# A change to a kernel

A Trainium2 kernel in raw Bass. Each change is traced through the code before it is run; then its result is given, and at the end why.

## The inputs

From the reference program:

~~~python
D_MODEL = 1024
BATCH = 1
SEQ = 512
DEPTH = 1
D_CONV = D_MODEL
CONV_K = 3
HEAD_DIM = 64
N_HEADS = D_MODEL // HEAD_DIM
N_KV_HEADS = 4
GROUP = N_HEADS // N_KV_HEADS
D_ATTN = N_HEADS * HEAD_DIM
D_KV = N_KV_HEADS * HEAD_DIM
WINDOW = 128
BLOCK = 128
ROPE_THETA = 10000.0
D_FF = 2816
N_MOD = 9
EPS = 1e-6
ADA_INIT = 0.5
NEG_INF = -1e30
IN_SPLITS = [D_CONV, D_CONV, D_CONV, D_ATTN, D_KV, D_KV, D_MODEL, D_MODEL]
IN_OFFSETS = [int(o) for o in np.cumsum(IN_SPLITS)[:-1]]
D_IN = int(sum(IN_SPLITS))
MEM_LEN = 256
MIX_WIDTH = D_MODEL
HGRN_WIDTH = MIX_WIDTH // 2
MLSTM_WIDTH = MIX_WIDTH - HGRN_WIDTH
HGRN_HEADS = 4
HGRN_HEAD_DIM = HGRN_WIDTH // HGRN_HEADS
MLSTM_HEADS = 4
MLSTM_HEAD_DIM = MLSTM_WIDTH // MLSTM_HEADS
CONV_WIDTH = 5
XATTN_HEADS = 4
XATTN_HEAD_DIM = D_MODEL // XATTN_HEADS
D_FF_2 = 4 * D_MODEL
CHUNK = 64
NORM_EPS = 1e-6
MLSTM_FGATE_BIAS = 3.0
D_IN_2 = 5 * HGRN_WIDTH + 4 * MLSTM_WIDTH + 4 * MLSTM_HEADS
_drawn_inputs = setup_inputs
def setup_inputs(seed=0):
    out = dict(first_inputs(seed))
    for name, value in second_inputs(seed + 1).items():
        if name != "x":
            out[name + "_2"] = value
    return out
def setup_inputs(seed=0):
    import zlib
    import numpy as np
    out = dict(_drawn_inputs(seed))
    spreads = {}
    factors = {'g_ffn1': 5.853,
     'sinks': 8.0,
     'g_ffn2': 6.203,
     'norm_xattn_2': 8.0,
     'norm_mem_2': 7.83,
     'hgrn_norm_2': 2.776,
     'mlstm_conv_b_2': 8.0,
     'mlstm_norm_2': 3.161,
     'norm_mlp_2': 6.451}
    for name, (base, spread) in spreads.items():
        noise = np.random.default_rng([zlib.crc32(name.encode()), seed]).standard_normal(out[name].shape)
        drawn = base * np.exp(spread * noise) if base else spread * noise
        out[name] = __import__('jax').numpy.asarray(drawn.astype(out[name].dtype))
    for name, factor in factors.items():
        out[name] = (out[name] * factor).astype(out[name].dtype)
    return out
~~~

## The kernel

This version passes the check below. Parts that the changes do not touch are left out, as marked.

~~~python
from contextlib import ExitStack
import numpy as np
import concourse.bass as bass
from concourse import mybir
ALU = mybir.AluOpType
ACT = mybir.ActivationFunctionType
AX_X = mybir.AxisListType.X
F32 = mybir.dt.float32
F32R = mybir.dt.float32r
U8 = mybir.dt.uint8
P = 128
S = 512
D = 1024
DC = D // P
NB = S // P
EPS = 1e-6
N_MOD = 9
N_ADA = N_MOD * DC
FF = 2816
FF_PARTS = (8, 8, 6)
# ... lines 21 to 25 left out
LEVELS = 7
# ... lines 27 to 31 left out
XATTN_SCALE = (D // NH2) ** -0.5
MLSTM_SCALE = P ** -0.5
V_FFN_LEN = 2 * (FF // P) + len(FF_PARTS) * DC
V_MIX = V_FFN_LEN
# ... lines 36 to 38 left out
V_WO = V_AP + 16
V_FFN = (0, V_WO + DC)
V_GATE = V_FFN[1] + V_FFN_LEN
V_HG = V_GATE + 1
V_ML = V_HG + 5 * NH2
V_WO2 = V_ML + 4 * NH2
V_XK = V_WO2 + DC
V_XV = V_XK + DC
V_XQ = V_XV + DC
# ... lines 48 to 68 stand in the diff
J_Y, J_O, J_M = 22, 30, 38
J_Y2, J_XO, J_MLP = 68, 76, 84
N_FFN1, N_MIX, N_FFN2, N_FINAL, N_MIX2, N_MEM, N_XATTN, N_MLP, N_OUT = range(9)
def columns(*names):
    at, where = 0, {}
    for name, n in names:
        where[name] = at
        at += n
    return where, at
VEC, N_VEC = columns(("c", DC), ("b_ada", N_ADA), ("gain", 9 * DC), ("conv_w", 3 * DC), ("b_in", 36), ("b_gate", 2),
                     ("lb", 8), ("hgrn_g", NH2), ("mconv_w", 5 * DC), ("mconv_b", DC), ("mlstm_g", NH2),
                     ("sinks", N_Q))
CON, N_CON = columns(("ident", P), ("ones", P), ("rot", P), ("tri", 2 * P), ("win", 2 * P), ("sel", 8 * P))
SUM, NEG_MAX, SINK, DEN, RDEN, ROW_MAX = range(6)
def build(nc, x_in, mem_in, vec_in, con_in, rope_in, mask_in, w8_in, w6_in, out):
    with ExitStack() as ctx:
        def sb(name, shape, dt=F32):
            return ctx.enter_context(nc.sbuf_tensor(name, shape, dt))
        def sem(name):
            return ctx.enter_context(nc.semaphore(name))
        bank = [ctx.enter_context(nc.psum_tensor(f"bank{i}", [P, S], F32)) for i in range(8)]
        raw = [sb(f"raw{i}", [P, DC * P]) for i in range(4)]
        whi = [sb(f"whi{i}", [P, DC * P], F32R) for i in range(2)]
        wlo = [sb(f"wlo{i}", [P, DC * P], F32R) for i in range(2)]
        xT = sb("xT", [P, DC, S])
        hhi = sb("hhi", [P, DC, S], F32R)
        hlo = sb("hlo", [P, DC, S], F32R)
        ghi = sb("ghi", [P, DC, S], F32R)
        glo = sb("glo", [P, DC, S], F32R)
        mem_hi = hhi[:, 4:8, :].rearrange("p c (a t) -> p (c a) t", t=MEM)
        mem_lo = hlo[:, 4:8, :].rearrange("p c (a t) -> p (c a) t", t=MEM)
        vec = sb("vec", [P, N_VEC])
        con = sb("con", [P, N_CON])
        level_mask = sb("level_mask", [P, 2 * LEVELS, P], U8)
# ... lines 103 to 108 stand in the diff
        lbs = sb("lbs", [P, 2, 8])
        lbt = sb("lbt", [P, 3, 8])
        neg_sink = sb("neg_sink", [P, N_Q])
        stat = sb("stat", [P, 2, 6, 4])
        acol = sb("acol", [P, 2, NB, 8])
        square = [sb(f"square{i}", [P, S]) for i in range(2)]
        square_sum = sb("square_sum", [P, S])
        rstd = sb("rstd", [P, S])
        normed = [sb(f"normed{i}", [P, S]) for i in range(2)]
        gate_in = [sb(f"gate_in{i}", [P, S]) for i in range(2)]
        opnd = [sb(f"opnd{i}", [P, S]) for i in range(2)]
        WORK = 16100
        work = sb("work", [P, WORK])
        at = [0]
        def place(*shape):
            n = int(np.prod(shape))
# ... lines 125 to 127 left out
            return a.rearrange("p (a b) -> p a b", b=shape[1]) if len(shape) == 2 else a
# ... lines 129 to 138 left out
        mask_f32 = qT[:, 0:4, :].rearrange("p a b -> p (a b)")[:, 0:2 * LEVELS * P]
        mask_f32 = mask_f32.rearrange("p (a b) -> p a b", b=P)
# ... lines 141 to 161 left out
        xv = place(2, D)
# ... lines 163 to 166 left out
        ident = con[:, CON["ident"]:CON["ident"] + P]
        ones = con[:, CON["ones"]:CON["ones"] + P]
        rot = con[:, CON["rot"]:CON["rot"] + P]
        tri = con[:, CON["tri"]:CON["tri"] + 2 * P].rearrange("p (a b) -> p a b", b=P)
        win = con[:, CON["win"]:CON["win"] + 2 * P]
        sel = con[:, CON["sel"]:CON["sel"] + 8 * P].rearrange("p (a b) -> p a b", b=P)
        def vcol(name, i=0, rows=P):
            return vec[0:rows, VEC[name] + i:VEC[name] + i + 1]
        def mod(kind, c):
            return mods[:, kind * DC + c:kind * DC + c + 1]
# ... lines 177 to 183 stand in the diff
        landed = [sem(f"landed{i}") for i in range(4)]
        w_hi = sem("w_hi")
# ... lines 186 to 191 stand in the diff
        setup_a = sem("setup_a")
        mods_done = sem("mods_done")
        sq_done, sq_added, sum_done = sem("sq_done"), sem("sq_added"), sem("sum_done")
        rstd_ln, rstd_done = sem("rstd_ln"), sem("rstd_done")
        normed_done, h_hi, h_ready = sem("normed_done"), sem("h_hi"), sem("h_ready")
        op_src, op_hi, op_ready = sem("op_src"), sem("op_hi"), sem("op_ready")
        rot_done, rope_mul, rope_done = sem("rot_done"), sem("rope_mul"), sem("rope_done")
        vT_done, vtok_done = sem("vT_done"), sem("vtok_done")
        conv_step, pad_done = sem("conv_step"), sem("pad_done")
        score_done, masked, row_max, neg_max = sem("score_done"), sem("masked"), sem("row_max"), sem("neg_max")
        sink_sum, exp_done, den_done, rden_done = sem("sink_sum"), sem("exp_done"), sem("den_done"), sem("rden_done")
        prob_done, turned, turned_out = sem("prob_done"), sem("turned"), sem("turned_out")
        pv_done, pv_out = sem("pv_done"), sem("pv_out")
        gated = sem("gated")
        gate_chain, acol_done = sem("gate_chain"), sem("acol_done")
        sig_done, fk_done = sem("sig_done"), sem("fk_done")
        lev_done, lev_taken, decay = sem("lev_done"), sem("lev_taken"), sem("decay")
        o2_done, hsq_done, hsum_done, hln_done, hrs_done, hnorm_t = (
            sem("o2_done"), sem("hsq_done"), sem("hsum_done"), sem("hln_done"), sem("hrs_done"), sem("hnorm_t"))
        tap_done, qk_done, bc_done, bc_out = sem("tap_done"), sem("qk_done"), sem("bc_done"), sem("bc_out")
        pair_done, d_arg, d_exp, s_mul, s_done = sem("pair_done"), sem("d_arg"), sem("d_exp"), sem("s_mul"), sem("s_done")
        nd_done, abs_done, ml_step = sem("nd_done"), sem("abs_done"), sem("ml_step")
        relu_done = sem("relu_done")
        out_v, stored = sem("out_v"), sem("stored")
# ... lines 216 to 243 left out
        def s_range(dr, b):
            if dr == 0:
                return b * P, S, sum(S - i * P for i in range(b))
            return 0, (b + 1) * P, sum((i + 1) * P for i in range(b))
        def unit_groups():
            out = []
            for h in range(NH2):
                nxt = range(V_HG + 5 * (h + 1), V_HG + 5 * (h + 2)) if h + 1 < NH2 else range(V_ML, V_ML + 4)
                out.append(("hg", h, list(nxt)))
            for h in range(NH2):
                out.append(("ml", h, list(range(V_ML + 4 * (h + 1), V_ML + 4 * (h + 2))) if h + 1 < NH2 else []))
            return out
        ITEM_SLOTS = [range(0, 4), range(4, 7), range(7, 10), range(10, 14), range(14, ITEMS)]
# ... lines 257 to 278 stand in the diff
                u0, u1 = raw_of(v0), raw_of(v0 + 2 * kc)
                for u in range(u0, u0 + 8):
                    load_at(u, u)
                with sp.Fori(1, kc // 2) as i:
# ... lines 283 to 289 stand in the diff
                for c in range(DC):
                    load_at(u1 + c, u1 + c if kc == DC else c, kc)
            def run(v0, v1, w0, kc=DC):
                for k in range(4):
                    load_at(raw_of(v0 + k), w0 + k, kc)
                if v1 - v0 >= 8:
                    with sp.Fori(1, (v1 - v0) // 4) as i:
                        for k in range(4):
                            sp.wait_ge(w_split, v0 + k - 3 + 4 * i)
                            load(raw_of(v0 + k), w0 + k + 4 * i, kc)
                for k in range((v1 - v0) // 4 * 4, v1 - v0):
                    load_at(raw_of(v0 + k), w0 + k, kc)
            down2 = V_FFN[1] + 60
            row0 = raw_of(V_MIX) - DC
            run(V_MIX, down2, row0)
            run(down2, V_GATE, DC, FF_PARTS[2])
            run(V_GATE, V_END, row0 + down2 - V_MIX)
            sp.wait_ge(stored, 16 * DC)
# ... lines 308 to 314 stand in the diff
                    pool.wait_ge(op_ready, J_Y2 + DC)
                    pool.dma_start(memT, mem_in).then_inc(mem_landed, 16)
                for c in range(1, DC):
                    pool.wait_ge(sq_done, DC * n + c + 1)
                    if c > 1:
                        pool.wait_ge(sq_added, (DC - 1) * n + c - 1)
                    nc.gpsimd.tensor_tensor(square_sum[:, 0:w], square_sum[:, 0:w], square[c % 2][:, 0:w],
                                            ALU.add).then_inc(sq_added, 1)
        @block.scalar
        def _(act):
            nxt = [0]
            def split(v, dv=0, u=None, du=0):
                kc = chunks_of(v)
                u = raw_of(v) if u is None else u
                act.wait_ge(landed[u % 4], 16 * (u // 4 + 1) + 16 * du)
                if v >= 2 or not isinstance(dv, int):
                    act.wait_ge(unit_done, v - 1 + 4 * dv)
                nc.scalar.activation(whi[v % 2][:, 0:kc * P], raw[u % 4][:, 0:kc * P], ACT.Copy).then_inc(w_hi, 1)
# ... lines 333 to 336 left out
            def norm_stats(n):
                w = width(n)
                for c in range(DC):
# ... lines 340 to 344 left out
                    dst = square_sum if c == 0 else square[c % 2]
                    nc.scalar.activation(dst[:, 0:w], norm_src(n, c), ACT.Square).then_inc(sq_done, 1)
# ... lines 347 to 349 left out
                nc.scalar.activation(rstd[:, 0:w], bank[4][:, 0:w], ACT.Ln, bias=eps_col[:, 0:1],
                                     scale=1.0 / D).then_inc(rstd_ln, 1)
# ... lines 352 to 369 left out
            def swiglu(f):
                base, j0 = V_FFN[f], J_FFN[f]
                for part, kc in enumerate(FF_PARTS):
                    v0, j1 = base + 24 * part, j0 + 8 * part
                    def body(i, last):
                        ru = 2 if f == 0 else 1
                        for k in range(2):
                            v = v0 + 2 * k
                            split(v + 1, i, raw_of(v + 1), ru * i)
                            act.wait_ge(unit_done, v + 1 + 4 * i)
                            nc.scalar.activation(gate_in[k][:], bank[0][:], ACT.Silu).then_inc(evac[0], 1)
                            if k == 0:
                                split(v + 2, i, raw_of(v + 2), ru * i)
                            elif not last:
                                split(v0, i + 1, raw_of(v0), ru * (i + 1))
                            else:
                                split(v + 2 + 4 * i)
                            act.wait_ge(evac[1], (v + 1) // 2 + 1 + 2 * i)
                            if isinstance(i, int):
# ... lines 389 to 395 stand in the diff
                        body(i, False)
                    body(kc // 2 - 1, True)
# ... lines 398 to 404 stand in the diff
            norm_stats(N_FFN1)
            split(0)
            norm_hi(N_FFN1)
            swiglu(0)
            norm_stats(N_MIX)
            norm_hi(N_MIX)
            for j in range(10):
                v = V_MIX + j
                split_next(v)
# ... lines 414 to 433 left out
            def step_turned(i, dst, kbs):
# ... lines 435 to 437 left out
                for kb in kbs:
                    ins = nc.scalar.activation(dst[:, kb, :], bank[4 + kb][:], ACT.Copy)
# ... lines 440 to 456 left out
            def gate_unit(v, base):
                c, k = divmod(v - base, 2)
# ... lines 459 to 510 left out
            def group_unit(v):
                split_next(v)
                if v < V_ML:
                    h, k = divmod(v - V_HG, 5)
                    s = hg[h % 2]
                    col = (0, 4, 8, 12, 16)[k] + h
# ... lines 517 to 521 left out
                    if k == 0:
                        evacuate(v, s["q"], ACT.Silu, bias=b_in(col))
                    elif k in (1, 2):
                        nc.scalar.activation(s[f"f{k - 1}"], bank[v % 2][:], ACT.Sigmoid,
                                             bias=b_in(col)).then_inc(sig_done, 1)
                        evacuate(v, s[f"k{k - 1}"], ACT.Sigmoid, bias=neg_b_in[:, col:col + 1], scale=-1.0)
                    elif k == 3:
                        if h > 0:
                            act.wait_ge(vT_done, 2 + h)
                        evacuate(v, gate_in[0][:], ACT.Identity, bias=b_in(col))
                    else:
                        evacuate(v, s["g"], ACT.Silu, bias=b_in(col))
                else:
                    h, k = divmod(v - V_ML, 4)
                    s = ml[h % 2]
                    col = 20 + 4 * k + h
                    act.wait_ge(unit_done, v + 1)
                    if h == 0 and k == 0:
                        act.wait_ge(pad_done, 3)
                    if h >= 2 and k == 0:
                        act.wait_ge(op_ready, J_Y2 + 4 + h - 1)
                    if k < 2:
                        evacuate(v, s["qk"[k]][:, 2:2 + S], ACT.Identity, bias=b_in(col))
                    elif k == 2:
                        act.wait_ge(vT_done, 2 + NH2 + h)
                        evacuate(v, gate_in[0][:], ACT.Identity, bias=b_in(col))
                    else:
                        evacuate(v, s["o"], ACT.Sigmoid, bias=b_in(col))
            def head_norm(h, src):
                nc.scalar.activation(square[0][:], src, ACT.Square).then_inc(hsq_done, 1)
                act.wait_ge(hsum_done, h + 1)
# ... lines 553 to 559 left out
            for kind, h, units in unit_groups():
# ... lines 561 to 567 left out
                for k in range(4):
                    act.wait_ge(bc_done, 4 * h + k + 1)
                    dst, func = (neg_m[k], ACT.Copy) if k < 2 else (em[k - 2], ACT.Exp)
                    if h > 0 and k == 0:
                        act.wait_ge(ml_step, ML_STEPS * h)
                    nc.scalar.activation(dst, bank[5][:], func).then_inc(bc_out, 1)
# ... lines 574 to 622 left out
            def mlp(i, last):
                for c in range(DC):
                    v = V_MLP + c
                    split(v + 1, 4 * i, raw_of(v + 1), 4 * i)
# ... lines 627 to 630 left out
                for c in range(DC):
                    v = V_MLP + DC + c
                    if c < DC - 1 or not last:
                        split(v + 1, 4 * i, raw_of(v + 1), 4 * i)
            with act.Fori(0, MLP_PARTS - 1) as i:
# ... lines 636 to 642 left out
        def _(dve):
            nxt = [0]
            def split(v, dv=0):
                kc = chunks_of(v)
                u = raw_of(v)
                dve.wait_ge(w_hi, v + 1 + 4 * dv)
                nc.vector.tensor_tensor(wlo[v % 2][:, 0:kc * P], raw[u % 4][:, 0:kc * P],
                                        whi[v % 2][:, 0:kc * P].bitcast(F32), ALU.subtract).then_inc(w_split, 1)
# ... lines 651 to 654 left out
            def stt(out_ap, in0, scalar, in1, op0, op1):
                return nc.vector.scalar_tensor_tensor(out=out_ap, in0=in0, scalar=scalar, in1=in1, op0=op0, op1=op1)
            def norm(n):
                w = width(n)
                dve.wait_ge(rstd_done, n + 1)
                def rest(c):
                    dve.wait_ge(h_hi, H_AT[n] + c + 1)
                    hi, lo = h_out(n, c)
                    stt(lo, normed[c % 2][:, 0:w], shift(n, c), hi.bitcast(F32), ALU.add,
                        ALU.subtract).then_inc(h_ready, 1)
                for c in range(DC):
                    if n in H_AT:
# ... lines 667 to 670 left out
                        dst = normed[c % 2][:, 0:w]
                    else:
                        dst = xT[:, c, :]
                    stt(dst, norm_src(n, c), gscale[:, n * DC + c:n * DC + c + 1], rstd[:, 0:w], ALU.mult,
# ... lines 675 to 678 left out
            def operand_lo(j, c, src=None, bufs=None):
                hi, lo = bufs or (ghi, glo)
                dve.wait_ge(op_hi, j + 1)
                nc.vector.tensor_tensor(lo[:, c, :], opnd[j % 2][:] if src is None else src,
                                        hi[:, c, :].bitcast(F32), ALU.subtract).then_inc(op_ready, 1)
            def residual(v, c, scale=None, dv=0):
                dve.wait_ge(unit_done, v + 1 + 4 * dv)
                if scale is None:
                    ins = nc.vector.tensor_tensor(xT[:, c, :], bank[v % 2][:], xT[:, c, :], ALU.add)
# ... lines 688 to 693 stand in the diff
                    v0, j1 = base + 24 * part, j0 + 8 * part
                    def body(i, last):
# ... lines 696 to 701 stand in the diff
                                split(v0, i + 1)
                            else:
                                split(v + 2 + 4 * i)
                            dve.wait_ge(evac[0], v // 2 + 1 + 2 * i)
                            dve.wait_ge(unit_done, v + 2 + 4 * i)
                            if j >= 2 or not isinstance(i, int) or i > 0:
                                dve.wait_ge(op_ready, j - 1 + 2 * i)
                            nc.vector.tensor_tensor(opnd[k][:], bank[1][:], gate_in[k][:], ALU.mult).then_inc(evac[1], 1)
                            dve.wait_ge(op_hi, j + 1 + 2 * i)
                            if isinstance(i, int):
                                g = slice(2 * i + k, 2 * i + k + 1)
                            else:
# ... lines 714 to 727 stand in the diff
                        dve.wait_ge(mods_done, 5)
                    v = v0 + 2 * kc
                    for c in range(DC):
                        split(v + c + 1)
                        residual(v + c, c, mod(2 if f == 0 else 8, c))
# ... lines 733 to 740 stand in the diff
            nc.vector.tensor_scalar(neg_sink[:], vec[:, VEC["sinks"]:VEC["sinks"] + N_Q], -1.0, None,
                                    ALU.mult).then_inc(setup_v, 1)
            dve.wait_ge(setup_a, 1)
            nc.vector.reciprocal(lbt[:, 2, :], lbt[:, 1, :]).then_inc(setup_v, 1)
            dve.wait_ge(setup_v, 3)
            nc.vector.tensor_tensor(lbt[:, 0, :], lbt[:, 1, :], lbt[:, 2, :], ALU.mult).then_inc(setup_v, 1)
            dve.wait_ge(setup_v, 4)
            nc.vector.tensor_tensor(lbs[:, 0, :], lbt[:, 0, :], lbt[:, 0, :], ALU.subtract).then_inc(setup_v, 1)
            dve.wait_ge(setup_v, 5)
# ... lines 750 to 774 stand in the diff
            dve.wait_ge(rope_in_s, 16)
            for j in range(10):
                v = V_MIX + j
                split_next(v)
                ra, rb = rope_a[:, 0:2, :].rearrange("p a b -> p (a b)"), rope_b[:, 0:2, :].rearrange("p a b -> p (a b)")
                dve.wait_ge(evac[v % 2], v // 2 + 1)
                if j > 0:
                    dve.wait_ge(rope_done, j)
                nc.vector.tensor_tensor(ra, gate_in[j % 2][:], rope[:, 0, :], ALU.mult).then_inc(rope_mul, 1)
# ... lines 784 to 786 left out
                dst = qT[:, j, :] if j < DC else kT[:, j - DC, :]
                nc.vector.tensor_tensor(dst, ra, rb, ALU.add).then_inc(rope_done, 1)
# ... lines 789 to 793 left out
            def softmax_first(i, S_, lo, sink, scale):
# ... lines 795 to 800 left out
                for a in range(2):
                    src = bank[2 + a][:].rearrange("p (h k) -> p h k", k=2 * P)[:, :, lo:]
                    dst = S_[p][:, 2 * a:2 * a + 2, lo:]
                    if sink:
                        mask = win[:, lo:].unsqueeze(1).to_broadcast([P, 2, 2 * P - lo])
                        stt(dst, src, scale, mask, ALU.mult, ALU.add).then_inc(masked, 1)
                    else:
                        nc.vector.tensor_scalar(dst, src, scale, None, ALU.mult).then_inc(masked, 1)
# ... lines 809 to 811 left out
                if sink:
                    g = i // 4
                    stt(stat[:, p, NEG_MAX, :], stat[:, p, ROW_MAX, :], -1.0, neg_sink[:, 4 * g:4 * g + 4], ALU.mult,
                        ALU.min).then_inc(neg_max, 1)
                    dve.wait_ge(neg_max, i + 1)
                    nc.vector.tensor_tensor(stat[:, p, SINK, :], stat[:, p, NEG_MAX, :],
                                            vec[:, VEC["sinks"] + 4 * g:VEC["sinks"] + 4 * g + 4],
                                            ALU.add).then_inc(sink_sum, 1)
# ... lines 820 to 822 left out
            def softmax_last(i, S_, lo, sink):
# ... lines 824 to 826 left out
                if sink:
                    nc.vector.tensor_tensor(stat[:, p, DEN, :], den, stat[:, p, SINK, :], ALU.add).then_inc(den_done, 1)
# ... lines 829 to 842 left out
            def conv_unit(v):
# ... lines 844 to 846 left out
                if k == 1:
# ... lines 848 to 851 left out
                    for tap in range(3):
# ... lines 853 to 856 left out
                        else:
                            dve.wait_ge(conv_step, 3 * c + tap)
                            ins = stt(conv_out, src, w, conv_out, ALU.mult, ALU.add)
# ... lines 860 to 866 left out
            def gate_unit(v, base):
                c, k = divmod(v - base, 2)
                split_next(v)
                if k == 1:
                    dve.wait_ge(evac[(v - 1) % 2], (v - 1) // 2 + 1)
                    dve.wait_ge(unit_done, v + 1)
                    if base == V_CP:
                        nc.vector.tensor_tensor(merged[:, c, :], bank[v % 2][:], gate_in[c % 2][:],
                                                ALU.mult).then_inc(evac[v % 2], 1)
                    else:
# ... lines 877 to 879 left out
                        nc.vector.tensor_tensor(merged[:, c, :], merged[:, c, :], conv_out, ALU.add).then_inc(gated, 1)
# ... lines 881 to 907 left out
            for dr in range(2):
                for t in "qk":
                    for cols in (slice(0, 2), slice(S + 2, S + 4)):
                        ins = nc.vector.memset(ml[dr][t][:, cols], 0.0)
            ins.then_inc(pad_done, 1)
# ... lines 913 to 920 left out
            link(stt(R["lf"], R["z"], 0.0, R["t"], ALU.min, ALU.subtract))
            for dr in range(2):
                rev = (lambda t: t) if dr == 0 else (lambda t: t[:, ::-1])
                a_row = R["a"] if dr == 0 else R["z"]
                link(nc.vector.tensor_tensor_scan(rev(R[f"cum{dr}"]), rev(R["lf"]), rev(R["lf"]), 0.0, ALU.add, ALU.bypass))
# ... lines 926 to 928 left out
                link(stt(gate_rows[64 + 32 * dr:72 + 32 * dr, :], R["t"], -1.0, R[f"cum{dr}"], ALU.mult, ALU.subtract))
            def group_unit(v):
                split_next(v)
                if v < V_ML:
                    h, k = divmod(v - V_HG, 5)
                    s = hg[h % 2]
                    if k in (1, 2):
                        d = k - 1
                        col = 4 * d + h
                        dve.wait_ge(sig_done, 2 * h + d + 1)
                        nc.vector.tensor_scalar(s[f"f{d}"], s[f"f{d}"], lbs[:, 1, col:col + 1], lbs[:, 0, col:col + 1],
                                                ALU.mult, ALU.add).then_inc(fk_done, 1)
                        dve.wait_ge(evac[v % 2], v // 2 + 1)
                        nc.vector.tensor_scalar(s[f"k{d}"], s[f"k{d}"], lbs[:, 1, col:col + 1], None,
# ... lines 943 to 951 left out
            def head_out(h, src, gname, gate):
                dve.wait_ge(hrs_done, h + 1)
                stt(normed[0][:], src, vcol(gname, h % NH2), rstd[:], ALU.mult, ALU.mult).then_inc(hnorm_t, 1)
# ... lines 955 to 970 left out
            def hg_items(h, zs):
                s = hg[h % 2]
                for z in zs:
# ... lines 974 to 981 left out
                    elif z <= 2 * LEVELS:
                        m, dr = divmod(z - 1, 2)
                        dve.wait_ge(lev_taken, ITEMS * h + z)
                        nc.vector.copy_predicated(diag, level_mask[:, 2 * m + dr, :].unsqueeze(1).to_broadcast([P, NB, P]),
# ... lines 986 to 1007 left out
            for kind, h, units in unit_groups():
                units = list(units)
                if kind == "hg":
# ... lines 1011 to 1014 left out
                    nc.vector.tensor_tensor(normed[1][:], s["k0"], s["k1"], ALU.add).then_inc(decay, 1)
# ... lines 1016 to 1030 left out
                for k, t in enumerate("qk"):
# ... lines 1032 to 1037 left out
                    for tap in range(5):
# ... lines 1039 to 1042 left out
                        else:
                            dve.wait_ge(tap_done, 10 * h + 5 * k + tap)
                            ins = stt(dmat[k], src, w, dmat[k], ALU.mult, ALU.add)
                        ins.then_inc(tap_done, 1)
                def arg(y):
# ... lines 1048 to 1051 left out
                    nc.vector.tensor_scalar(dmat[dr][:, t0:t1], neg_m[dr][:, t0:t1], acol[:, dr, b, 4 * dr + h:4 * dr + h + 1],
                                            0.0, ALU.add, ALU.min).then_inc(d_arg, 1)
# ... lines 1054 to 1060 left out
                for y in range(2 * NB):
# ... lines 1062 to 1067 left out
                    stt(sT[dr][:, at_:at_ + t1 - t0], bank[2 + b % 2][:, t0:t1], MLSTM_SCALE, dmat[dr][:, t0:t1],
# ... lines 1069 to 1085 left out
                step(nc.vector.tensor_tensor(ml_h[0], ml_h[0], ml_h[1], ALU.add))
# ... lines 1087 to 1135 left out
            with dve.Fori(0, MLP_PARTS - 1) as i:
# ... lines 1137 to 1140 left out
        def _(pe):
            def unit(v, src, dv=0, n=S, first=None, rows=None):
                kc = chunks_of(v)
                hi, lo = src
                pe.wait_ge(w_split, v + 1 + 4 * dv)
                if v >= 2 or not isinstance(dv, int):
                    pe.wait_ge(evac[v % 2], v // 2 + 2 * dv)
                wh, wl = whi[v % 2], wlo[v % 2]
                outs = ((bank[v % 2], 0),) if rows is None else rows
                for dst, off in outs:
                    m = P if rows is None else 8
                    for c in range(kc):
                        if first is not None:
                            pe.wait_ge(first[0], first[1] + c + 1)
                        ws = slice(c * P + off, c * P + off + m)
                        nc.tensor.matmul(dst[0:m, 0:n], wh[:, ws], hi[:, c, :], start=c == 0, stop=False)
                        nc.tensor.matmul(dst[0:m, 0:n], wh[:, ws], lo[:, c, :], start=False, stop=False)
# ... lines 1158 to 1169 stand in the diff
                nc.tensor.matmul(bank[4][:, 0:w], ones, square_sum[:, 0:w], start=True, stop=True).then_inc(sum_done, 1)
            def swiglu(f):
                base, j0 = V_FFN[f], J_FFN[f]
                n = (N_FFN1, N_FFN2)[f]
                for part, kc in enumerate(FF_PARTS):
                    v0, j1, a0 = base + 24 * part, j0 + 8 * part, ADA_PART[part]
                    def body(i, first=None):
# ... lines 1177 to 1201 stand in the diff
            def rotate(j):
                v = V_MIX + j
                pe.wait_ge(evac[v % 2], v // 2 + 1)
                if j >= 2:
                    pe.wait_ge(rope_mul, 2 * (j - 1))
                nc.tensor.matmul(bank[2 + j % 2][:], rot, gate_in[j % 2][:], start=True, stop=True).then_inc(rot_done, 1)
            def turn_values(src, dst, nblk):
                for b in range(nblk):
                    ins = nc.tensor.transpose(dst[:, b * P:(b + 1) * P], src[:, b * P:(b + 1) * P], ident)
# ... lines 1211 to 1334 left out
            def head_sum(h):
# ... lines 1336 to 1338 left out
                nc.tensor.matmul(bank[4][:], ones, square[0][:], start=True, stop=True).then_inc(hsum_done, 1)
            for kind, h, units in unit_groups():
# ... lines 1341 to 1382 left out
                for dr in range(2):
                    order = range(NB) if dr == 0 else range(NB - 1, -1, -1)
                    for which in range(2):
                        dst = bank[(6, 7)[dr]] if which == 0 else bank[(5, 3)[dr]]
                        for k, b in enumerate(order):
                            t0, t1, at_ = s_range(dr, b)
                            lhs = s["v"][:, b * P:(b + 1) * P] if which == 0 else ones
                            ins = nc.tensor.matmul(dst[:, t0:t1], lhs, sT[dr][:, at_:at_ + t1 - t0], start=k == 0,
# ... lines 1391 to 1442 left out
            with pe.Fori(1, MLP_PARTS) as i:
                mlp(i, None)
            norm_sum(N_OUT)
def constants():
    con = np.zeros((P, N_CON), np.float32)
    i = np.arange(P)
    con[i, CON["ident"] + i] = 1
    con[:, CON["ones"]:CON["ones"] + P] = 1
    for half in (0, HD):
        k = half + np.arange(HD // 2)
        con[k + HD // 2, CON["rot"] + k] = -1
        con[k, CON["rot"] + k + HD // 2] = 1
    con[:, CON["tri"]:CON["tri"] + P] = i[:, None] <= i[None, :]
    con[:, CON["tri"] + P:CON["tri"] + 2 * P] = i[:, None] >= i[None, :]
    diff = P + i[:, None] - np.arange(2 * P)[None, :]
    con[:, CON["win"]:CON["win"] + 2 * P] = np.where((diff >= 0) & (diff < P), 0, -1e30)
    for base in (0, 32, 64, 96):
        for r in range(8):
            con[base + r, CON["sel"] + r * P:CON["sel"] + (r + 1) * P] = 1
# ... lines 1462 to 1470 left out
    return con, np.ascontiguousarray(rope, dtype=np.float32), mask
def tiles(w):
    k, n = w.shape
    return w.reshape(k // P, P, n // P, P).transpose(2, 1, 0, 3).reshape(n // P, P, k)
def feature_major(x):
    t, d = x.shape
    return np.ascontiguousarray(x.reshape(t, d // P, P).transpose(2, 1, 0))
def in_turn(*units):
    return np.stack(units, axis=1).reshape(-1, *units[0].shape[1:])
def pack(a):
    heads = np.array([[4 * (2 * m + half) + j for half in range(2)] for m in range(2) for j in range(4)]).ravel()
    order = (heads[:, None] * HD + np.arange(HD)).ravel()
    def swiglu(w_gu, w_down):
        gu = in_turn(tiles(w_gu[:, :FF]), tiles(w_gu[:, FF:]))
        out, at = [], 0
        for kc in FF_PARTS:
            out.append((gu[2 * at:2 * (at + kc)], tiles(w_down[at * P:(at + kc) * P])))
# ... lines 1488 to 1498 stand in the diff
    w8 += [tiles(q[:, order]), tiles(k), tiles(v), in_turn(tiles(c), tiles(u), tiles(b)),
           in_turn(tiles(zc), tiles(a["w_conv_proj"][0])), in_turn(tiles(za), tiles(a["w_attn_proj"][0][order])),
           tiles(a["w_out"][0])]
    for gu, down in swiglu(a["w2_gu"][0], a["w2_down"][0]):
        w8.append(gu)
        (w8 if down.shape[2] == D else w6).append(down)
    w_in = a["w_in_2"][0]
    gates = np.zeros((D, P), np.float32)
    gates[:, :16] = w_in[:, 36 * P:]
    t = tiles(w_in[:, :36 * P]).reshape(9, 4, P, D)
    w8 += [tiles(gates), t[:5].transpose(1, 0, 2, 3).reshape(-1, P, D), t[5:].transpose(1, 0, 2, 3).reshape(-1, P, D),
           tiles(a["w_out_2"][0]), tiles(a["w_xkv_2"][0]), tiles(a["w_xq_2"][0]), tiles(a["w_xo_2"][0])]
    up = tiles(a["w_up_2"][0])
    for part in range(MLP_PARTS):
        w8 += [up[part * DC:(part + 1) * DC], tiles(a["w_down_2"][0][part * D:(part + 1) * D])]
    return np.concatenate(w8), np.concatenate(w6)
def pack_vectors(a):
    def cols(x):
        return x.reshape(-1, P).T
    vec = np.zeros((P, N_VEC), np.float32)
# ... lines 1519 to 1521 left out
    for name, x in (("c", cols(a["c"])), ("b_ada", cols(a["b_ada"])), ("gain", cols(np.concatenate(gains))),
# ... lines 1523 to 1527 left out
        vec[:x.shape[0], VEC[name]:VEC[name] + x.shape[1]] = x
    return vec
def kernel(**inputs):
# ... lines 1531 to 1533 left out
    con, rope, mask = constants()
    w8, w6 = pack(a)
    arrays = {"x_t": feature_major(a["x"][0]), "mem_t": feature_major(a["mem_2"][0]), "vectors": pack_vectors(a),
              "constants": con, "rope": rope, "level_mask_in": mask, "w8": w8, "w6": w6}
    nc = bacc.Bacc("TRN2", target_bir_lowering=False, num_devices=1)
    args = [nc.dram_tensor(n, x.shape, mybir.dt.from_np(x.dtype), kind="ExternalInput").ap() for n, x in arrays.items()]
    args.append(nc.dram_tensor("y_t", (P, DC, S), F32, kind="ExternalOutput").ap())
    build(nc, *args)
    y = run_bass_kernel_spmd(nc, [arrays], core_ids=[0]).results[0]["y_t"]
    return np.ascontiguousarray(y.transpose(2, 1, 0)).reshape(1, S, D)
~~~

## The check

Each version is built for the chip and then run in the instruction-level simulator with its race detector on. The run must end, and the outputs must be finite and agree with the reference within bounds. A version can fail by a data race, a semaphore race, a deadlock, NaN or inf, wrong values, a read of memory that it has not written, or a refusal by the build. The simulator fills memory that was never written with NaN and refuses most reads of bytes that still belong to an earlier tile.

## Change 1, to the kernel above

~~~diff
--- before.py
+++ after.py
@@ -48,21 +48,22 @@
 V_XO = V_XQ + DC
 V_MLP = V_XO + DC
 V_END = V_MLP + 2 * MLP_PARTS * DC
-ADA_HEAD_N, ADA_FIRST = 2 * DC, 3 * DC
-ADA_PART = (24, 40, 56, 68)
+ADA_HEAD_N = 2 * DC
+ADA_TAIL = 4
+ADA_PART = (16, 36, 56, 72)
+PART_LEN = 44
 def raw_of(v):
-    if v >= 60:
-        return v + 72
+    if v >= V_FFN_LEN - DC:
+        return v + N_ADA
     part = v // 24
-    base, k = ADA_FIRST + 40 * part, v - 24 * part
-    return base + 2 * k if k < 16 else base + 16 + k
+    base, k, gu = ADA_HEAD_N + PART_LEN * part, v - 24 * part, 2 * FF_PARTS[part]
+    return base + 2 * k if k < gu else base + gu + ADA_TAIL + k
 def raw_of_ada(a):
-    if a < ADA_FIRST:
+    if a < ADA_HEAD_N:
         return a
-    if a >= ADA_PART[3]:
-        return 128 + (a - ADA_PART[3])
-    part = (a - ADA_FIRST) // 16
-    return ADA_FIRST + 40 * part + 2 * (a - ADA_PART[part]) + 1
+    part = sum(a >= start for start in ADA_PART[1:])
+    base, k, gu = ADA_HEAD_N + PART_LEN * part, a - ADA_PART[part], 2 * FF_PARTS[part]
+    return base + 2 * k + 1 if k < gu else base + gu + k
 def chunks_of(v):
     return FF_PARTS[2] if any(base + 60 <= v < base + V_FFN_LEN for base in V_FFN) else DC
 J_FFN = (0, 46)
@@ -103,6 +104,7 @@
         mods = sb("mods", [P, N_ADA])
         gscale = sb("gscale", [P, 9 * DC])
         cact = sb("cact", [P, DC])
+        ada_acc = [sb(f"ada_acc{i}", [P, P]) for i in range(2)]
         zero_col = sb("zero_col", [P, 1])
         eps_col = sb("eps_col", [P, 1])
         neg_b_in = sb("neg_b_in", [P, 36])
@@ -177,7 +179,7 @@
         SH = {N_FFN1: 0, N_MIX: 3, N_FFN2: 6}
         def shift(n, c):
             return mod(SH[n], c) if n in SH else zero_col[:, 0:1]
-        small_in = sem("small_in")
+        small_in, con_landed, mask_landed = sem("small_in"), sem("con_landed"), sem("mask_landed")
         rope_in_s = sem("rope_landed")
         x_landed = sem("x_landed")
         mem_landed = sem("mem_landed")
@@ -186,6 +188,7 @@
         w_split = sem("w_split")
         unit_done = sem("unit_done")
         evac = [sem(f"evac{i}") for i in range(2)]
+        ada_step = sem("ada_step")
         ada_done = sem("ada_done")
         cact_ready = sem("cact_ready")
         setup_v = sem("setup_v")
@@ -257,22 +260,20 @@
         @block.sync
         def _(sp):
             sp.dma_start(vec[:], vec_in).then_inc(small_in, 16)
-            sp.dma_start(con[:], con_in).then_inc(small_in, 16)
-            sp.dma_start(mask_f32, mask_in).then_inc(small_in, 16)
             def load(u, w, kc=DC):
                 src = w8_in if kc == DC else w6_in
                 sp.dma_start(raw[u % 4][:, 0:kc * P], src[w]).then_inc(landed[u % 4], 16)
             user = {raw_of(v): (w_split, v + 1) for v in range(V_END)}
-            user |= {raw_of_ada(a): (ada_done, a + 1) for a in range(N_ADA)}
+            user |= {raw_of_ada(a): (ada_step, DC * (a + 1)) for a in range(N_ADA)}
             def load_at(u, w, kc=DC):
                 if u >= 4:
                     sp.wait_ge(*user[u - 4])
                 load(u, w, kc)
             for u in range(4):
                 load_at(u, u)
-            with sp.Fori(1, ADA_FIRST // 4) as i:
+            with sp.Fori(1, ADA_HEAD_N // 4) as i:
                 for k in range(4):
-                    sp.wait_ge(ada_done, 4 * i + k - 3)
+                    sp.wait_ge(ada_step, DC * (k - 3) + 4 * DC * i)
                     load(k, 4 * i + k)
             for part, kc in enumerate(FF_PARTS):
                 v0, a0 = 24 * part, ADA_PART[part]
@@ -283,7 +284,7 @@
                     for k in range(4):
                         sp.wait_ge(w_split, v0 + k - 1 + 4 * i)
                         load(u0 + 2 * k, u0 + 2 * k + 8 * i)
-                        sp.wait_ge(ada_done, a0 + k - 1 + 4 * i)
+                        sp.wait_ge(ada_step, DC * (a0 + k - 1) + 4 * DC * i)
                         load(u0 + 2 * k + 1, u0 + 2 * k + 1 + 8 * i)
                 for u in range(u0 + 4 * kc, u1):
                     load_at(u, u)
@@ -308,7 +309,9 @@
         @block.gpsimd
         def _(pool):
             pool.dma_start(xT[:], x_in).then_inc(x_landed, 16)
+            pool.dma_start(con[:], con_in).then_inc(con_landed, 16)
             pool.dma_start(rope, rope_in).then_inc(rope_in_s, 16)
+            pool.dma_start(mask_f32, mask_in).then_inc(mask_landed, 16)
             for n in range(9):
                 w = width(n)
                 if n == N_MEM:
@@ -389,7 +392,7 @@
                                 g = slice(2 * i + k, 2 * i + k + 1)
                             else:
                                 g = bass.ds(2 * i + k, 1)
-                                act.wait_ge(small_in, 48)
+                                act.wait_ge(small_in, 16)
                             nc.scalar.activation(ghi[:, g, :], opnd[k][:].unsqueeze(1), ACT.Copy).then_inc(op_hi, 1)
                     body(0, False)
                     with act.Fori(1, kc // 2 - 1) as i:
@@ -398,7 +401,7 @@
                     for c in range(DC):
                         split(v0 + 2 * kc + c + 1)
                 nxt[0] = base + V_FFN_LEN + 1
-            act.wait_ge(small_in, 48)
+            act.wait_ge(small_in, 16)
             nc.scalar.activation(cact[:], vec[:, VEC["c"]:VEC["c"] + DC], ACT.Silu).then_inc(cact_ready, 1)
             act.wait_ge(setup_v, 1)
             nc.scalar.activation(lbt[:, 1, :], lbt[:, 0, :], ACT.Exp).then_inc(setup_a, 1)
@@ -688,6 +691,25 @@
                 else:
                     ins = stt(xT[:, c, :], bank[v % 2][:], scale, xT[:, c, :], ALU.mult, ALU.add)
                 ins.then_inc(evac[v % 2], 1)
+            def ada(a, da=0):
+                u, acc = raw_of_ada(a), ada_acc[a % 2][:]
+                straight = isinstance(da, int)
+                dve.wait_ge(landed[u % 4], 16 * (u // 4 + 1) + (4 * da if straight and a < ADA_HEAD_N else
+                                                                4 * da if a < ADA_HEAD_N else 8 * da))
+                if a >= 2 or not straight:
+                    dve.wait_ge(ada_done, a - 1 + da)
+                for c in range(DC):
+                    w = raw[u % 4][:, c * P:(c + 1) * P]
+                    if c == 0:
+                        ins = nc.vector.tensor_scalar(acc, w, cact[:, 0:1], None, ALU.mult)
+                    else:
+                        dve.wait_ge(ada_step, DC * a + c + DC * da)
+                        ins = stt(acc, w, cact[:, c:c + 1], acc, ALU.mult, ALU.add)
+                    ins.then_inc(ada_step, 1)
+            def take_mods(a0, a1):
+                dve.wait_ge(ada_done, a1)
+                nc.vector.tensor_tensor(mods[:, a0:a1], bank[7][:, a0:a1], vec[:, VEC["b_ada"] + a0:VEC["b_ada"] + a1],
+                                        ALU.add).then_inc(mods_done, 1)
             def swiglu(f):
                 base, j0 = V_FFN[f], J_FFN[f]
                 for part, kc in enumerate(FF_PARTS):
@@ -696,6 +718,8 @@
                         for k in range(2):
                             v, j = v0 + 2 * k, j1 + k
                             split(v + 1, i)
+                            if f == 0:
+                                ada(ADA_PART[part] + 2 * k, 4 * i)
                             if k == 0:
                                 split(v + 2, i)
                             elif not last:
@@ -714,14 +738,17 @@
                                 g = bass.ds(2 * i + k, 1)
                             nc.vector.tensor_tensor(glo[:, g, :], opnd[k][:].unsqueeze(1), ghi[:, g, :].bitcast(F32),
                                                     ALU.subtract).then_inc(op_ready, 1)
+                            if f == 0:
+                                ada(ADA_PART[part] + 2 * k + 1, 4 * i)
                     body(0, False)
                     with dve.Fori(1, kc // 2 - 1) as i:
                         body(i, False)
                     body(kc // 2 - 1, True)
+                    if f == 0:
+                        for a in range(ADA_PART[part + 1] - ADA_TAIL, ADA_PART[part + 1]):
+                            ada(a)
+                        take_mods(ADA_PART[part], ADA_PART[part + 1])
                     if f == 0 and part == 0:
-                        dve.wait_ge(ada_done, ADA_FIRST)
-                        nc.vector.tensor_tensor(mods[:, 2 * DC:3 * DC], bank[5][:, 0:DC],
-                                                vec[:, VEC["b_ada"] + 2 * DC:VEC["b_ada"] + 3 * DC], ALU.add).then_inc(mods_done, 1)
                         dve.wait_ge(mods_done, 4)
                         nc.vector.tensor_scalar(mods[:, 2 * DC:3 * DC], mods[:, 2 * DC:3 * DC], 0.5, None,
                                                 ALU.mult).then_inc(mods_done, 1)
@@ -733,8 +760,7 @@
                 nxt[0] = base + V_FFN_LEN + 1
             for t, val in ((zero_col, 0.0), (eps_col, EPS)):
                 nc.vector.memset(t[:], val)
-            dve.wait_ge(small_in, 48)
-            nc.vector.tensor_copy(level_mask[:], mask_f32)
+            dve.wait_ge(small_in, 16)
             lbv = vec[:, VEC["lb"]:VEC["lb"] + 8]
             nc.vector.tensor_tensor(lbt[:, 0, :], lbv, lbv, ALU.subtract).then_inc(setup_v, 1)
             nc.vector.tensor_scalar(neg_b_in[:], vec[:, VEC["b_in"]:VEC["b_in"] + 36], -1.0, None, ALU.mult)
@@ -750,25 +776,29 @@
             nc.vector.tensor_scalar(lbs[:, 1, :], lbs[:, 0, :], -1.0, 1.0, ALU.mult, ALU.add).then_inc(setup_v, 1)
             gain = vec[:, VEC["gain"]:VEC["gain"] + 9 * DC]
             nc.vector.tensor_copy(gscale[:], gain).then_inc(mods_done, 1)
-            dve.wait_ge(ada_done, ADA_HEAD_N)
-            nc.vector.tensor_tensor(mods[:, 0:16], bank[6][:, 0:16], vec[:, VEC["b_ada"]:VEC["b_ada"] + 16],
-                                    ALU.add).then_inc(mods_done, 1)
+            dve.wait_ge(cact_ready, 1)
+            for a in range(4):
+                ada(a)
+            with dve.Fori(1, ADA_HEAD_N // 4) as i:
+                for a in range(4):
+                    ada(a, 4 * i)
+            take_mods(0, ADA_HEAD_N)
             dve.wait_ge(mods_done, 2)
             stt(gscale[:, 0:DC], mods[:, DC:2 * DC], 1.0, gain[:, 0:DC], ALU.add, ALU.mult).then_inc(mods_done, 1)
             dve.wait_ge(mods_done, 3)
             norm(N_FFN1)
             split(0)
             swiglu(0)
-            dve.wait_ge(ada_done, N_ADA)
-            nc.vector.tensor_tensor(mods[:, 24:N_ADA], bank[7][:, 24:N_ADA], vec[:, VEC["b_ada"] + 24:VEC["b_ada"] + N_ADA],
-                                    ALU.add).then_inc(mods_done, 1)
-            dve.wait_ge(mods_done, 6)
+            dve.wait_ge(mods_done, 7)
             for n in (N_MIX, N_FFN2):
                 k = SH[n] + 1
                 stt(gscale[:, n * DC:(n + 1) * DC], mods[:, k * DC:(k + 1) * DC], 1.0, gain[:, n * DC:(n + 1) * DC],
                     ALU.add, ALU.mult).then_inc(mods_done, 1)
             nc.vector.tensor_scalar(mods[:, 8 * DC:], mods[:, 8 * DC:], 0.5, None, ALU.mult).then_inc(mods_done, 1)
-            dve.wait_ge(mods_done, 9)
+            dve.wait_ge(mods_done, 10)
+            dve.wait_ge(mask_landed, 16)
+            dve.wait_ge(con_landed, 16)
+            nc.vector.tensor_copy(level_mask[:], mask_f32).then_inc(pad_done, 1)
             norm(N_MIX)
             for i in range(2):
                 nc.vector.memset(conv_in[i][:, 0:2], 0.0).then_inc(pad_done, 1)
@@ -1158,12 +1188,11 @@
                         ins = nc.tensor.matmul(dst[0:m, 0:n], wl[:, ws], hi[:, c, :], start=False, stop=c == kc - 1)
                 ins.then_inc(unit_done, 1)
             H, G, M = (hhi, hlo), (ghi, glo), (mem_hi, mem_lo)
-            def ada(u, dst, turns=0):
-                pe.wait_ge(landed[u % 4], 16 * (u // 4 + 1) + 16 * turns)
-                for c in range(DC):
-                    ins = nc.tensor.matmul(dst, raw[u % 4][:, c * P:(c + 1) * P], cact[:, c:c + 1], start=c == 0,
-                                           stop=c == DC - 1)
-                ins.then_inc(ada_done, 1)
+            def ada(a, da=0):
+                pe.wait_ge(ada_step, DC * (a + 1) + DC * da)
+                col = slice(a + da, a + da + 1) if isinstance(da, int) else bass.ds(a + da, 1)
+                nc.tensor.matmul(bank[7][:, col], ada_acc[a % 2][:], ones[:, 0:1], start=True,
+                                 stop=True).then_inc(ada_done, 1)
             def norm_sum(n):
                 w = width(n)
                 pe.wait_ge(sq_added, (DC - 1) * (n + 1))
@@ -1177,25 +1206,23 @@
                         for k in range(4):
                             unit(v0 + k, H, i, first=first if k == 0 else None)
                             if f == 0:
-                                col = (slice(a0 + 4 * i + k, a0 + 4 * i + k + 1) if isinstance(i, int)
-                                       else bass.ds(a0 + 4 * i + k, 1))
-                                ada(raw_of_ada(a0 + k), bank[7][:, col], 2 * i)
+                                ada(a0 + k, 4 * i)
+                    if f == 0:
+                        pe.wait_ge(mods_done, (2, 4, 6)[part])
                     body(0, (h_ready, H_AT[n]) if part == 0 else None)
                     with pe.Fori(1, kc // 2) as i:
                         body(i)
-                    if f == 0 and part == 2:
-                        for a in range(ADA_PART[3], N_ADA):
-                            ada(raw_of_ada(a), bank[7][:, a:a + 1])
+                    if f == 0:
+                        for a in range(ADA_PART[part + 1] - ADA_TAIL, ADA_PART[part + 1]):
+                            ada(a)
                     for c in range(DC):
                         unit(v0 + 2 * kc + c, G, first=(op_ready, j1) if c == 0 else None)
-            pe.wait_ge(cact_ready, 1)
+            pe.wait_ge(con_landed, 16)
             for a in range(4):
-                ada(a, bank[6][:, a:a + 1])
+                ada(a)
             with pe.Fori(1, ADA_HEAD_N // 4) as i:
-                for k in range(4):
-                    ada(k, bank[6][:, bass.ds(4 * i + k, 1)], i)
-            for a in range(ADA_HEAD_N, ADA_FIRST):
-                ada(a, bank[5][:, a - ADA_HEAD_N:a - ADA_HEAD_N + 1])
+                for a in range(4):
+                    ada(a, 4 * i)
             norm_sum(N_FFN1)
             swiglu(0)
             norm_sum(N_MIX)
@@ -1488,11 +1515,10 @@
             at += kc
         return out
     ada = tiles(a["w_ada"][0])
-    w8, w6 = [ada[:ADA_FIRST]], []
+    w8, w6 = [ada[:ADA_HEAD_N]], []
     for part, (gu, down) in enumerate(swiglu(a["w1_gu"][0], a["w1_down"][0])):
-        w8.append(in_turn(gu, ada[ADA_PART[part]:ADA_PART[part] + len(gu)]))
-        if part == 2:
-            w8.append(ada[ADA_PART[3]:])
+        own = ada[ADA_PART[part]:ADA_PART[part + 1]]
+        w8 += [in_turn(gu, own[:len(gu)]), own[len(gu):]]
         (w8 if down.shape[2] == D else w6).append(down)
     w_in = a["w_in"][0]
     b, c, u, q, k, v, zc, za = np.split(w_in, np.cumsum([D, D, D, D, 256, 256, D]), axis=1)
~~~

### Trace

1. The hunks, in order.
- Index maps: `ADA_HEAD_N` 16, `ADA_TAIL` 4, `ADA_PART` (16, 36, 56, 72), `PART_LEN` 44, `raw_of`, `raw_of_ada`.
- SBUF: new `ada_acc0/1` [128,128] F32.
- Semaphores: `con_landed`, `mask_landed`, `ada_step`.
- SP: only `vec` on `small_in`; raw slots once freed by `ada_done` are now freed by `ada_step`.
- Pool: loads `con` and `mask_f32`.
- ACT: `small_in` waits drop from 48 to 16.
- DVE: new `ada` (8 multiply-add steps per tile) and `take_mods` (reads bank 7); `swiglu` calls both.
- DVE setup: the `level_mask` copy moves after `swiglu(0)` and increments `pad_done`; the `mods_done` counts change.
- PE: `ada` becomes one matmul on `ones[:, 0:1]` into bank 7; waits on `mods_done` (2, 4, 6) and `con_landed`.
- Pack: `w8` order.

2. Index maps. Part 0: v 0..15 give raw 16, 18, .., 46; ada 16..31 give 17, 19, .., 47; ada 32..35 give 48..51; v 16..23 give 16+16+4+16 = 52..59. Part 1 starts at 60, part 2 at 104. Part 2: v 48..59 give 104..126, ada 56..67 give 105..127, the tail gives 128..131, and v 60 gives 132. `pack` lays 16, then 32+4+8, 32+4+8, 24+4, which is 132 rows in `w8`, and `row0` = 140-8 = 132. The maps and the packing agree.

3. Is the new sum the same value? acc[p,m] = sum over c of w[p,c,m]*cact[p,c], and the matmul with `ones[:, 0:1]` sums over p. This equals the old eight-matmul product. Operands are F32 in SBUF and the output is one PSUM column; `start=True` clears bits, not data, as the Trainium skill's PSUM page states, so earlier columns survive. Legal and equal.

4. Does `ada_acc` get overwritten early? DVE waits `ada_done` >= a-1+da before step c = 0, which covers PE's read of tile a-2. Each later step waits `DC * a + c + DC * da`, so step 7 waits for the result of step 6. PE waits for 8*(a+1). For a = 16, PE needs 136; for a = 20 (da = 4) it needs 168. Ordered.

5. Landing counts on DVE: head tile a = 1, i = 2 gives u = 9 and landed[1] >= 16+32 = 48, its third load. Part tile a = 18, i = 1 has base raw 21 and actual raw 29; landed[1] >= 96+32 = 128, the eighth load of that slot. Correct.

6. Bank 7: `take_mods` reads it while PE may write? After the head, PE goes to `norm_sum` in bank 4 and then waits `mods_done` 2, which is `take_mods(0, 16)`. After the part 0 tail, PE runs down units in banks 0/1 and waits 4 before the next part; `take_mods(16, 36)` is increment 4. The part 1 take is 6 and the part 2 take is 7. DVE then waits 7, makes three more, and waits 10. Counts and bank accesses are in order.

7. `pad_done` now gets an increment from the mask copy, so ACT's `act.wait_ge(pad_done, 3)` passes before the mlstm memset's increment. Does that leave a race? ACT's evacuation of an ML unit follows `unit_done`; PE's unit follows `w_split` made by DVE `split_next` calls that stand after the memset on the same queue. The memset columns 0:2 and S+2:S+4 are also disjoint from 2:2+S. The chain closes it.

8. `con` readers: PE waits `con_landed` before its first use of `ones`; DVE waits it before norm(N_MIX), ahead of `win`. `level_mask` is copied after `mask_landed` and before DVE writes `qT`. Left-out lines that might wait on `small_in` cannot be tested here.

9. Slot reuse in part 0's first trip. SP loads u = 20 after `w_split` 1, u = 21 after `ada_step` 136 (a = 16), u = 22 after `w_split` 2, u = 23 after 144 (a = 17). DVE runs split(1), ada(16), split(2), ..., ada(17), split(3), ada(18), split(4). Split(4) needs u = 24, whose load waits `w_split` 3, and SP reaches it once a = 17 is finished. DVE has already done both. The middle trip i = 1 has the same shape: split(8) needs u = 32, whose load waits `w_split` 7; u = 31 before it waits a = 21, done. Progress holds there.

10. Last trip of part 0, `body(3, True)`, k = 1, so v = 2. DVE executes `split(v + 1, i)` = split(15), then ada(16+2, 12), which is tile 30, then `split(v + 2 + 4 * i)` = split(16). Only afterwards come the product, `ada(... 2 * k + 1 ...)` for tile 31, and, outside the body, tail tiles 32..35. At split(16) the value of `ada_step` is 8*31 = 248.

11. What does split(16) need? DVE waits `w_hi` >= 17. ACT's seventeenth split is split(16) with u = raw_of(16) = 52, slot 0, which waits landed[0] >= 16*14 = 224, the load of u = 52 itself.

12. When does SP issue u = 52? After the loop it runs `for u in range(u0 + 4 * kc, u1)`, u = 48..51. u = 48 waits `w_split` 15; u = 49 waits tile 30 (248), met; u = 50 waits `w_split` 16, met by split(15). u = 51 waits user[47], tile 31, `ada_step` >= 256. DVE issues tile 31 only after split(16). SP stops there. Even past it, u = 52 waits user[48], which is raw_of_ada(32): `ada_step` >= 264, a tail tile issued later still.

13. Can anything else break the cycle? `ada_step` is incremented only by DVE `ada`, and raw slot 0 is filled for u = 52 only by SP in order. VectorE's strict FIFO queue, as the Trainium skill's TensorE page states it, cannot run tile 31 ahead of the blocked subtract. In part 0 the old layout put the down tiles directly after the interleaved ones, and PE freed the ada slots on its own queue; the four tail tiles and the DVE placement create the loop. DVE waits for ACT, ACT for SP's load, SP for DVE.

14. Weighing: steps 2 to 9 show no earlier fault on the printed lines. The cycle in steps 10 to 13 depends on no timing and is met in part 0 of the first feed-forward block, before any output. The forecast is a hang.

Verdict before the run: it deadlocks (chance of passing: 3 in 100).

### Result

The version deadlocked.

~~~text
DeadlockException: Deadlock detected!
simulate(): machine quiescent with 7 timeline(s) still parked — deadlock:
  Core 0: SP waits for DVE, DVE waits for ACT, ACT waits for SP.
  The program has branches, so an instruction said to be still to come may never run.
  Core 0: SP is stuck at I-218 (DMACopy, kernel.py:265): ada_step (Sem115) is 248 and must be >= 256. DVE I-4011 (TensorScalarPtr, kernel.py:704) would add 1, but comes 5 instructions after I-4002, where DVE is stuck; 295 more instructions would add to it.
  Core 0: DVE is stuck at I-4002 (TensorTensor, kernel.py:652): w_hi (Sem110) is 16 and must be >= 17. ACT I-985 (Activation, kernel.py:335) would add 1, but comes 1 instruction after I-984, where ACT is stuck; 292 more instructions would add to it.
  Core 0: ACT is stuck at I-984 (EventSemaphore, just before kernel.py:335): landed0 (Sem106) is 208 and must be >= 224. SP I-220 (DMACopy, kernel.py:265) would add 16, but comes 1 instruction after I-218, where SP is stuck; 22 more instructions would add to it.
  Core 0: PL is stuck at I-668 (TensorTensor, kernel.py:324): sq_done (Sem121) is 8 and must be >= 10. ACT I-1246 (Activation, kernel.py:349) would add 1, but comes 143 instructions after I-984, where ACT is stuck; 63 more instructions would add to it.
  Core 0: PE is stuck at I-17114 (FusedRegOps, just before kernel.py:1194): ada_step (Sem115) is 248 and must be >= 256. DVE I-4011 (TensorScalarPtr, kernel.py:704) would add 1, but comes 5 instructions after I-4002, where DVE is stuck; 295 more instructions would add to it.
~~~

## Trying a fix

Steps 10 to 12: `ada_step` 248 below 256 holds SP, `w_hi` 16 below 17 DVE, `landed0` 208 below 224 ACT. Tile 31 and the tail must precede `split(v + 2 + 4 * i)`. The mask copy's extra `pad_done` increment (step 7) shifts old counts; drop it.

~~~diff
--- before.py
+++ after.py
@@ -726,4 +726,8 @@
                                 split(v0, i + 1)
                             else:
+                                if f == 0:
+                                    ada(ADA_PART[part] + 2 * k + 1, 4 * i)
+                                    for a in range(ADA_PART[part + 1] - ADA_TAIL, ADA_PART[part + 1]):
+                                        ada(a)
                                 split(v + 2 + 4 * i)
                             dve.wait_ge(evac[0], v // 2 + 1 + 2 * i)
@@ -739,5 +743,5 @@
                             nc.vector.tensor_tensor(glo[:, g, :], opnd[k][:].unsqueeze(1), ghi[:, g, :].bitcast(F32),
                                                     ALU.subtract).then_inc(op_ready, 1)
-                            if f == 0:
+                            if f == 0 and not (last and k == 1):
                                 ada(ADA_PART[part] + 2 * k + 1, 4 * i)
                     body(0, False)
@@ -746,6 +750,4 @@
                     body(kc // 2 - 1, True)
                     if f == 0:
-                        for a in range(ADA_PART[part + 1] - ADA_TAIL, ADA_PART[part + 1]):
-                            ada(a)
                         take_mods(ADA_PART[part], ADA_PART[part + 1])
                     if f == 0 and part == 0:
@@ -799,5 +801,5 @@
             dve.wait_ge(mask_landed, 16)
             dve.wait_ge(con_landed, 16)
-            nc.vector.tensor_copy(level_mask[:], mask_f32).then_inc(pad_done, 1)
+            nc.vector.tensor_copy(level_mask[:], mask_f32)
             norm(N_MIX)
             for i in range(2):
~~~

Tiles 31 to 35 need only loads 47 to 51, which earlier splits and tiles 30 and 31 release, and PE steps up to `ada(33)`, which need neither split(16) nor the product of unit 15. Load 52 then follows tile 32. Part 2 has the same order with three trips. `pad_done` regains its old counts. The remaining risk is a race in left-out lines, or on `level_mask`, whose copy now rests on later DVE increments; it looks moderate. Chance of passing: 81 in 100.

The patched version passed the check.

The run confirms that no wait is left unmet and that values and races pass; it was not run on a chip. The patch cures the cycle but delays `split(16)` and the last product behind five tiles. "the tail must precede" is too strong: at that split only tiles 31 and 32 must. Load 47 is released by tile 29, not 30 or 31. Another load order might also avoid the cycle, but `raw_of`, `raw_of_ada`, SP's loads and `pack` would have to agree. The `pad_done` hunk was not tested alone.

## Why change 1 failed

The rule that decides it comes from the code: neither the load that an instruction needs, nor any load ahead of it on the same in-order queue, may wait for work that stands behind that instruction on the consumer's own queue. The Trainium skill's TensorE page gives VectorE as strict FIFO, so nothing slips past the blocked subtract. Before the change the first down tile of part 0 directly followed the interleaved ones, and its slot was released by an earlier split. A chip would hang too (not run).

The trace in hindsight. Steps 10 to 13 decided it, and their values agree with the message.

Step 9 was a sound check that the earlier trips progress, and the message shows that they did. The first run passed PE's wait on `con_landed`, but stopped before step 7 and the rest of step 8 could be tested. The patched version ran through both and passed, which supports step 8, whose unseen waits evidently blocked nothing. It does not settle step 7: the patched version takes the extra `pad_done` increment back, so whether the wait of 3 would have failed with it was not run. Step 7 also leans on `split_next`, whose body is left out.

To carry over. When tiles are inserted into a shared ring that is loaded strictly in order, check for each load issued ahead of the one a consumer now waits for whether the release it needs comes later on that same consumer's queue, or on a queue that itself waits for that consumer, above all in the peeled last trip. Check the awaited load's own release in the same way.
